# A change to a kernel

A Trainium2 kernel in Tile for eight cores. Each change is traced through the code before it is run; then its result is given, and at the end why.

## The inputs

From the reference program:

~~~python
D_MODEL = 1024
BATCH = 1
SEQ = 1024
DEPTH = 1
HEAD_DIM = 64
A_HEADS = 4
A_VDIM = 2 * HEAD_DIM
B_HEADS = 8
B_KV_HEADS = 2
B_WINDOW = 128
C_HEADS = 8
C_KV_HEADS = 2
CMP_BLOCK = 32
CMP_STRIDE = 16
CMP_HIDDEN = 256
SEL_BLOCK = 64
N_SELECT = 16
C_WINDOW = 512
MIX_WIDTH = B_HEADS * HEAD_DIM
N_BRANCH = 3
D_FF = 4 * D_MODEL
NUM_BUCKETS = 32
MAX_DISTANCE = 128
TOTAL_HEADS = A_HEADS + B_HEADS + C_HEADS
Q_BLOCK = 128
SEL_Q_BLOCK = 64
NEG_INF = -1e30
FORCE_BONUS = 1e4
EPS = 1e-6
SPLIT_SIZES = (
    A_HEADS * 2 * HEAD_DIM,
    A_HEADS * 2 * HEAD_DIM,
    A_HEADS * A_VDIM,
    B_HEADS * HEAD_DIM,
    B_KV_HEADS * HEAD_DIM,
    B_KV_HEADS * HEAD_DIM,
    C_HEADS * HEAD_DIM,
    6 * C_KV_HEADS * HEAD_DIM,
    C_HEADS * 3,
    N_BRANCH * D_MODEL,
)
IN_COLS = sum(SPLIT_SIZES)
kernel_name = 'hybrid_gated_diffattn_swa_nsa'
_drawn_inputs = setup_float32
def setup_float32(seed: int = 0) -> dict:
    key = jax.random.key(0)
    ks = jax.random.split(key, 17)
    def nrm(k, shape, scale):
        return jax.random.normal(k, shape, jnp.float32) * scale
    return {
        'x': nrm(ks[0], (BATCH, SEQ, D_MODEL), 1.0),
        'w_in': nrm(ks[1], (DEPTH, D_MODEL, IN_COLS), D_MODEL ** -0.5),
        'qk_gain': 1.0 + nrm(ks[2], (DEPTH, 8, HEAD_DIM), 0.1),
        'diff_lambda': nrm(ks[3], (DEPTH, 4, HEAD_DIM), 0.1),
        'diff_subln': 1.0 + nrm(ks[4], (DEPTH, A_VDIM), 0.1),
        'sinks': nrm(ks[5], (DEPTH, B_HEADS), 0.5),
        'cmp_pos': nrm(ks[6], (DEPTH, 2, CMP_BLOCK, HEAD_DIM), 0.5),
        'cmp_w1': nrm(ks[7], (DEPTH, 2, CMP_BLOCK * HEAD_DIM, CMP_HIDDEN), (CMP_BLOCK * HEAD_DIM) ** -0.5),
        'cmp_w2': nrm(ks[8], (DEPTH, 2, CMP_HIDDEN, HEAD_DIM), CMP_HIDDEN ** -0.5),
        'w_branch': nrm(ks[9], (DEPTH, N_BRANCH, MIX_WIDTH, D_MODEL), MIX_WIDTH ** -0.5),
        'w_out': nrm(ks[10], (DEPTH, D_MODEL, D_MODEL), D_MODEL ** -0.5),
        'norm_mix': 1.0 + nrm(ks[11], (DEPTH, D_MODEL), 0.1),
        'norm_mlp': 1.0 + nrm(ks[12], (DEPTH, D_MODEL), 0.1),
        'w_up': nrm(ks[13], (DEPTH, D_MODEL, D_FF), D_MODEL ** -0.5),
        'w_down': nrm(ks[14], (DEPTH, D_FF, D_MODEL), D_FF ** -0.5),
        'rel_bias': nrm(ks[15], (NUM_BUCKETS, TOTAL_HEADS), 0.5),
    }
def setup_float32(seed=0):
    import zlib
    import numpy as np
    out = dict(_drawn_inputs(seed))
    spreads = {}
    factors = {'diff_lambda': 8.0, 'sinks': 8.0}
    for name, (base, spread) in spreads.items():
        noise = np.random.default_rng([zlib.crc32(name.encode()), seed]).standard_normal(out[name].shape)
        drawn = base * np.exp(spread * noise) if base else spread * noise
        out[name] = __import__('jax').numpy.asarray(drawn.astype(out[name].dtype))
    for name, factor in factors.items():
        out[name] = (out[name] * factor).astype(out[name].dtype)
    return out
def setup_inputs():
    return {k: jnp.asarray(v).astype(jnp.bfloat16) for k, v in setup_float32(0).items()}
~~~

## The kernel

This version passes the check below. Parts that the changes do not touch are left out, as marked.

~~~python
import contextlib
import math
import ml_dtypes
import numpy as np
import concourse.bass as bass
import concourse.tile as tile
from concourse import mybir
BF = mybir.dt.bfloat16
F32 = mybir.dt.float32
ALU = mybir.AluOpType
ACT = mybir.ActivationFunctionType
AX = mybir.AxisListType
GROUPS = [list(range(8))]
NEG = -1e30
EPS = 1e-6
LAM_INIT = 0.8 - 0.6 * math.exp(0.0)
VOFF = 640
F1 = 640 + 328
VA, VB, VS, VW, VG = VOFF, VOFF + 129, VOFF + 194, VOFF + 259, VOFF + 324
SAFE = 60.0
def input_shard_spec():
    return {"x": (None, ("core_a", "core_b", "hbm"), None)}
def _bucket(n):
    n = np.maximum(n, 0)
    nf = np.maximum(n, 1).astype(np.float32)
    large = 16 + (np.log(nf / np.float32(16)) / np.float32(math.log(8.0)) * 16).astype(np.int32)
    return np.where(n < 16, n, np.minimum(large, 31))
def _constants():
    c = np.zeros((128, 1536), np.float32)
    c[:, 0:128] = np.eye(128)
    c[:, 128:256] = np.eye(128)[::-1]
    r = np.arange(128)[:, None]
    k = np.arange(128)[None, :]
    c[:, 256:384] = np.where(r >= k, NEG, 0.0)
    u = np.arange(119)[None, :] - 56
    c[:, 384:503] = np.where(16 * u <= r - 31, 0.0, NEG)
    c[:, 503] = (np.arange(128) >= 31).astype(np.float32)
    t = np.arange(1024)[None, :]
    c[:, 512:1536] = np.where(16 * r + 31 <= t, 0.0, NEG)
    return c
def _onehot():
    dist = np.arange(384) - 127
    b = _bucket(dist)
    out = np.zeros((33, 2, 384), np.float32)
    for j in range(383):
        for s in range(2):
            if not (dist[j] >= 0 and (s == 0 or dist[j] < 128)):
                out[32, s, j] = 1.0
                continue
            out[b[j], s, j] += 1.0
            if s == 0:
                out[31, s, j] -= 1.0
    return out.reshape(33, 768)
def _bc(ap, shape):
    return ap.broadcast_to(list(shape))
def kernel(tc, ins, outs):
    nc = tc.nc
    out = outs[0]
    pid = nc.gpsimd.partition_id()
    x = ins["x"][0]
    w_in = ins["w_in"][0].rearrange("(k p) c -> p k c", p=128)
    cdram = nc.inline_tensor(_constants().astype(ml_dtypes.bfloat16), name="consts")
    odram = nc.inline_tensor(_onehot().astype(ml_dtypes.bfloat16), name="onehot")
    gdram = nc.dram_tensor("gband", [40, 384], BF)
    es = contextlib.ExitStack()
    with es:
        cp = es.enter_context(tc.sbuf_pool(name="const", bufs=1))
        wp = es.enter_context(tc.sbuf_pool(name="weights", bufs=8))
        big = es.enter_context(tc.sbuf_pool(name="big", bufs=1))
        wk = es.enter_context(tc.sbuf_pool(name="work", bufs=2))
        sm = es.enter_context(tc.sbuf_pool(name="small", bufs=4))
        ps_s = es.enter_context(tc.psum_pool(name="ps_s", bufs=3))
        ps_o = es.enter_context(tc.psum_pool(name="ps_o", bufs=2))
        def S():
            return ps_s.tile([128, 1024], F32, name="s", tag="s")
        def T():
            return ps_s.tile([128, 1024], BF, name="t", tag="s")
        def O():
            return ps_o.tile([128, 512], F32, name="o")
        xt = big.tile([128, 1024], BF, name="xt")
        nc.sync.dma_start(out=xt[:], in_=x)
        def wload(src, n=512):
            t = wp.tile([128, 8, 512], BF, name="w")
            if src.shape[1] == 4:
                nc.sync.dma_start(out=t[:].rearrange("p (k a) c -> p k (a c)", a=2), in_=src)
            else:
                nc.sync.dma_start(out=t[:, :, 0:n], in_=src)
            return t
        gld = nc.gpsimd.dma_start
        cst = cp.tile([128, 1536], BF, name="cst")
        gmix = cp.tile([128, 1024], BF, name="gmix")
        gld(out=gmix[:], in_=ins["norm_mix"][0:1, :].broadcast_to([128, 1024]))
        gld(out=cst[:], in_=cdram[:, :])
        gains = cp.tile([128, 8, 64], BF, name="gains")
        gld(out=gains[:], in_=ins["qk_gain"][0:1].broadcast_to([128, 8, 64]))
        ident = cst[:, 0:128]
        anti = cst[:, 128:256]
        qkv_cols = [(0, 512), (512, 512), (1024, 512), (1536, 512), (2048, 256), (2304, 512), (2816, 512), (3328, 280)]
        wq = [wload(w_in[:, :, c0:c0 + n], n) for c0, n in qkv_cols]
        ohm = cp.tile([33, 768], BF, name="ohm")
        gld(out=ohm[:], in_=odram[:, :])
        rb = cp.tile([33, 20], BF, name="rb")
        nc.vector.memset(rb[:], NEG)
        gld(out=rb[0:32, :], in_=ins["rel_bias"][:, :])
        prm = cp.tile([1, 648], BF, name="prm")
        gld(out=prm[:, 0:640], in_=ins["rel_bias"][:, :].rearrange("a b -> (a b)").unsqueeze(0))
        gld(out=prm[:, 640:648], in_=ins["sinks"][0:1, :])
        cpos = cp.tile([32, 2, 64], BF, name="cpos")
        gld(out=cpos[:], in_=ins["cmp_pos"][0].rearrange("a b c -> b a c"))
        cw2 = cp.tile([128, 2, 2, 64], BF, name="cw2")
        gld(out=cw2[:], in_=ins["cmp_w2"][0].rearrange("a (k p) d -> p a k d", p=128))
        dlam = cp.tile([128, 4, 64], BF, name="dlam")
        gld(out=dlam[:], in_=ins["diff_lambda"][0:1].broadcast_to([128, 4, 64]))
        subln = cp.tile([128, 128], BF, name="subln")
        gld(out=subln[:], in_=ins["diff_subln"][0:1].broadcast_to([128, 128]))
        gmlp = cp.tile([128, 1024], BF, name="gmlp")
        gld(out=gmlp[:], in_=ins["norm_mlp"][0:1].broadcast_to([128, 1024]))
        sink = cp.tile([128, 1], BF, name="sink")
        nc.gpsimd.dma_start(out=sink[:], in_=ins["sinks"][0:1, bass.ds(pid, 1)].broadcast_to([128, 1]))
        wm = [wload(w_in[:, :, 3608 + 512 * i:3608 + 512 * (i + 1)]) for i in range(2)]
        cw1 = []
        for hv in range(2):
            t = big.tile([128, 16, 256], BF, name=f"cw1{hv}", tag=f"e{hv}")
            for a in range(2):
                nc.sync.dma_start(out=t[a * 64:(a + 1) * 64], in_=ins["cmp_w1"][0, a, hv * 1024:(hv + 1) * 1024].rearrange("(j d) h -> d j h", d=64))
            cw1.append(t)
        wm += [wload(w_in[:, :, 3608 + 512 * i:3608 + 512 * (i + 1)]) for i in range(2, 6)]
        def rstd_of(ss, n, d, tag):
            ms = sm.tile([128, n], F32, name="ms" + tag)
            nc.vector.tensor_scalar(out=ms[:], in0=ss, scalar1=1.0 / d, scalar2=EPS, op0=ALU.mult, op1=ALU.add)
            sd = sm.tile([128, n], F32, name="sd" + tag)
            nc.scalar.activation(sd[:], ms[:], ACT.Sqrt)
            rs = sm.tile([128, n], F32, name="rs" + tag)
            nc.vector.reciprocal(rs[:], sd[:])
            return rs
        def rms_T(src, g, tag):
            junk = wk.tile([128, 1024], BF, name="junk", tag="h")
            ss = sm.tile([128, 1], F32, name="ss")
            nc.scalar.activation(junk[:], src, ACT.Square, accum_out=ss[:])
            rs = rstd_of(ss[:], 1, 1024, "x")
            h = wk.tile([128, 1024], BF, name="h", tag="h")
            nc.vector.scalar_tensor_tensor(out=h[:], in0=src, scalar=rs[:], in1=g, op0=ALU.mult, op1=ALU.mult)
            pt = T()
            for k in range(8):
                nc.tensor.transpose(pt[:, k * 128:(k + 1) * 128], h[:, k * 128:(k + 1) * 128], ident)
            hT = big.tile([128, 8, 128], BF, name="hT" + tag, tag={"a": "hTa", "b": "ptc"}[tag])
            nc.vector.tensor_copy(hT[:].rearrange("p a b -> p (a b)"), pt[:])
            return hT
        hT = rms_T(xt[:], gmix[:], "a")
        band = cp.tile([20, 2, 384], BF, name="band")
        for s in range(2):
            pb = O()
            nc.tensor.matmul(pb[0:20, 0:384], rb[:], ohm[:, s * 384:(s + 1) * 384], start=True, stop=True)
            nc.vector.tensor_copy(band[:, s, :], pb[0:20, 0:384])
        gld(out=gdram[:, :].rearrange("(h s) u -> h s u", s=2), in_=band[:])
        hank = []
        for nm, row in (("hA", (pid // 2) * 2), ("hB", (pid + 4) * 2 + 1), ("hC", (pid + 12) * 2)):
            t = cp.tile([128, 256], BF, name=nm)
            g0 = gdram[bass.ds(row, 1), 0:256]
            gld(out=t[:], in_=bass.AP(g0.tensor, g0.offset, [[1, 128], [1, 256]]))
            hank.append(t)
        hA, hB, hC = hank
        gcomb = cp.tile([128, 5, 64], F32, name="gcomb")
        for i, (a, b) in enumerate(((0, 1), (2, 3), (4, 5), (4, 6), (4, 7))):
            nc.vector.scalar_tensor_tensor(out=gcomb[:, i, :], in0=gains[:, a, :], scalar=0.125, in1=gains[:, b, :], op0=ALU.mult, op1=ALU.mult)
        bnd = sm.tile([1, 4], F32, name="bnd")
        nc.vector.tensor_reduce(bnd[:, 0:1], gcomb[0:1].rearrange("p a b -> p (a b)"), AX.X, ALU.max, apply_absolute_value=True)
        nc.vector.tensor_reduce(bnd[:, 1:2], prm[:, 0:640], AX.X, ALU.max, apply_absolute_value=True)
        nc.vector.tensor_reduce(bnd[:, 2:3], prm[:, 640:648], AX.X, ALU.max, apply_absolute_value=True)
        nc.vector.tensor_scalar(out=bnd[:, 0:1], in0=bnd[:, 0:1], scalar1=64.5, scalar2=None, op0=ALU.mult)
        nc.vector.scalar_tensor_tensor(out=bnd[:, 0:1], in0=bnd[:, 1:2], scalar=2.0, in1=bnd[:, 0:1], op0=ALU.mult, op1=ALU.add)
        nc.vector.tensor_tensor(bnd[:, 0:1], bnd[:, 0:1], bnd[:, 2:3], ALU.max)
        flag = cp.tile([1, 1], mybir.dt.int32, name="flag")
        nc.vector.tensor_scalar(out=flag[:], in0=bnd[:, 0:1], scalar1=SAFE, scalar2=None, op0=ALU.is_le)
        def proj(w, n):
            p = S()
            for k in range(8):
                nc.tensor.matmul(p[:, 0:n], hT[:, k, :], w[:, k, 0:n], start=(k == 0), stop=(k == 7))
            return p
        src1 = big.tile([128, 8, F1], BF, name="src1", tag="src1")
        stgt = big.tile([128, 3, 8, 128], BF, name="stgt", tag="z1")
        stg = [stgt[:, i] for i in range(3)]
        stk = big.tile([128, 2, 2, 128], BF, name="stk")
        def head_rstd(p, nh, tag):
            sq = wk.tile([128, 512], F32, name="sq", tag="sq", bufs=3)
            nc.scalar.activation(sq[:, 0:nh * 64], p, ACT.Square)
            ss = sm.tile([128, 8], F32, name="ssq")
            nc.vector.tensor_reduce(ss[:, 0:nh], sq[:, 0:nh * 64].rearrange("p (h d) -> p h d", d=64), AX.X, ALU.add)
            return rstd_of(ss[:, 0:nh], nh, 64, "q")
        def qnorm(p, nh, dst, gi):
            rs = head_rstd(p, nh, "q")
            pv = p.rearrange("p (h d) -> p h d", d=64)
            rb_ = _bc(rs[:].unsqueeze(2), [128, nh, 64])
            if gi is None:
                nc.vector.tensor_tensor(dst, pv, rb_, ALU.mult)
            else:
                t = wk.tile([128, 8, 64], BF, name="kn", tag="kn")
                nc.vector.tensor_tensor(t[:, 0:nh], pv, rb_, ALU.mult)
                return t
            return None
        def gmul(eng, dst, t, gi, shape):
            eng.tensor_tensor(dst, t, _bc(gcomb[:, gi, :].unsqueeze(1), shape), ALU.mult)
        p = proj(wq[0], 512)
# ... lines 204 to 233 left out
        cgt = wk.tile([128, 24], F32, name="cgt")
# ... lines 235 to 244 left out
        pt = T()
        for a in range(2):
            for g in range(2):
                j = a * 2 + g
                nc.tensor.transpose(pt[:, j * 128:(j + 1) * 128], stk[:, a, g, :], ident)
        for a in range(2):
            for g in range(2):
                j = a * 2 + g
                e = nc.vector.tensor_copy if g else nc.scalar.copy
                e(src1[:, g * 4:(g + 1) * 4, 384 + a * 128:512 + a * 128], _bc(pt[:, j * 128:(j + 1) * 128].unsqueeze(1), [128, 4, 128]))
        dst1 = big.tile([128, 8, F1], BF, name="dst1")
        def a2a(dst, src, f):
            with tc.collective(replica_groups=GROUPS, shared_outs=[dst[:]], sems=1) as cc:
                inc = cc.remote_dma_broadcast_einops(dst[:], src[:], remote_sem=cc.sems[0], rearrange="R p S f -> S p R f")
                cc.wait_inc(cc.sems[0], inc, acquire=[dst[:]])
        a2a(dst1, src1, F1)
        gate = big.tile([128, 3072], BF, name="gate", tag="gate")
        def mgate(i):
            p = proj(wm[i], 512)
            th = wk.tile([128, 512], BF, name="th")
            nc.scalar.activation(th[:], p[:, 0:512], ACT.Tanh, scale=0.5)
            nc.vector.tensor_scalar(out=gate[:, i * 512:(i + 1) * 512], in0=th[:], scalar1=1.0, scalar2=0.5, op0=ALU.add, op1=ALU.mult)
        for i in range(2):
            mgate(i)
        wb = [wload(ins["w_branch"][0, n].rearrange("(k p) c -> p k c", p=128)) for n in range(3)]
        wo = [wload(ins["w_out"][0].rearrange("(k p) c -> p k c", p=128)[:, :, i * 512:(i + 1) * 512]) for i in range(2)]
        pposT = T()
        nc.tensor.transpose(pposT[:, 0:32], cpos[:].rearrange("p a d -> p (a d)"), cst[0:32, 0:32])
        posT = cp.tile([128, 32], BF, name="posT")
        nc.vector.tensor_copy(posT[:], pposT[:, 0:32])
        xc = big.tile([128, 32, 64], BF, name="xc", tag="m4")
        raw = big.tile([128, 16, 64], BF, name="raw", tag="m2")
        nc.vector.tensor_copy(raw[:].rearrange("p j (r n) -> p r n j", n=8), dst1[:, :, 512:640].rearrange("p r (n j) -> p r n j", j=16))
        for hf in range(2):
            nc.vector.tensor_tensor(
                xc[:, hf * 16:(hf + 1) * 16, 0:63], raw[:, :, hf:hf + 63],
                _bc(posT[:, hf * 16:(hf + 1) * 16].unsqueeze(2), [128, 16, 63]), ALU.add)
        vc = cp.tile([64, 65], BF, name="vc")
        nc.vector.memset(vc[:], 1.0)
        kcT = cp.tile([64, 64], BF, name="kcT")
        mhalf = cp.tile([128, 8], F32, name="mhalf")
        nc.vector.memset(mhalf[:], -0.5)
        src2 = big.tile([128, 8, 256], BF, name="src2")
        def compress():
            u = wk.tile([128, 4, 64], F32, name="gu", tag="kn0", bufs=1)
            for a in range(2):
                po = O()
                for hf in range(2):
                    for j in range(32):
                        nc.tensor.matmul(po[:, hf * 64:hf * 64 + 63], cw1[j // 16][a * 64:(a + 1) * 64, j % 16, hf * 128:(hf + 1) * 128],
                                         xc[a * 64:(a + 1) * 64, j, 0:63], start=(j == 0), stop=(j == 31))
                nc.vector.tensor_copy(u[:, 2 * a:2 * a + 2, 0:63], po[:, 0:128].rearrange("p (h n) -> p h n", n=64)[:, :, 0:63])
            uv = u[:, :, 0:63]
            u2 = wk.tile([128, 4, 64], F32, name="gu2", tag="kn1", bufs=2)
            u3 = wk.tile([128, 4, 64], F32, name="gu3", tag="kn1", bufs=2)
            gel = wk.tile([128, 4, 64], BF, name="gel", bufs=1)
            nc.vector.tensor_tensor(u2[:, :, 0:63], uv, uv, ALU.mult)
            nc.vector.tensor_scalar(out=u2[:, :, 0:63], in0=u2[:, :, 0:63], scalar1=0.044715, scalar2=1.0, op0=ALU.mult, op1=ALU.add)
            nc.vector.tensor_tensor(u3[:, :, 0:63], u2[:, :, 0:63], uv, ALU.mult)
            nc.scalar.activation(u3[:, :, 0:63], u3[:, :, 0:63], ACT.Tanh, scale=math.sqrt(2.0 / math.pi))
            nc.vector.scalar_tensor_tensor(out=gel[:, :, 0:63], in0=u3[:, :, 0:63], scalar=1.0, in1=uv, op0=ALU.add, op1=ALU.mult)
            pk = O()
            for a in range(2):
                for hf in range(2):
                    nc.tensor.matmul(pk[0:63, a * 64:(a + 1) * 64], gel[:, 2 * a + hf, 0:63], cw2[:, a, hf, :], start=(hf == 0), stop=(hf == 1))
            kcv = wk.tile([64, 128], F32, name="kcv", bufs=1)
            nc.vector.tensor_scalar_mul(kcv[0:63, :], pk[0:63, 0:128], 0.5)
            nc.vector.tensor_copy(vc[0:63, 0:64], kcv[0:63, 64:128])
            ksq = wk.tile([64, 64], F32, name="ksq", bufs=1)
            kss = sm.tile([64, 1], F32, name="kss")
            nc.scalar.activation(ksq[0:63, :], kcv[0:63, 0:64], ACT.Square, accum_out=kss[0:63, :])
            nc.vector.tensor_scalar(out=kss[0:63, :], in0=kss[0:63, :], scalar1=1.0 / 64, scalar2=EPS, op0=ALU.mult, op1=ALU.add)
            krs = sm.tile([64, 1], F32, name="krs")
            nc.gpsimd.tensor_tensor(krs[0:63, :], kss[0:63, :], mhalf[0:63, 0:1], ALU.pow)
            kcn = wk.tile([64, 64], BF, name="kcn", bufs=1)
            nc.vector.scalar_tensor_tensor(out=kcn[0:63, :], in0=kcv[0:63, 0:64], scalar=krs[0:63, :], in1=gcomb[0:63, 2, :], op0=ALU.mult, op1=ALU.mult)
            pt = T()
            nc.tensor.transpose(pt[0:64, 0:63], kcn[0:63, :], cst[0:63, 0:63])
            nc.vector.tensor_copy(kcT[:, 0:63], pt[0:64, 0:63])
        def attend_plain():
            esk = sm.tile([128, 5], F32, name="esk")
            nc.vector.memset(esk[:], 0.0)
            nc.vector.memset(esk[:, 2:3], 1e-35)
            nc.scalar.activation(esk[:, 1:2], sink[:], ACT.Exp)
            kinds = {"A": (0, 0, 1, hA, 8), "B": (64, 0, 1, hB, 2), "S": (0, 2, 3, hC, 8), "W": (64, 2, 3, hC, 5)}
            where = {}
            def step(j, segs):
                sp = S()
                off = 0
                mm = []
                for kind, kb in segs:
                    row, qt, kt, hk, span = kinds[kind]
                    q1 = min(8, kb + span)
                    c = off
                    for q in range(kb, q1 if kb < 7 or kind in "AS" else kb):
                        where[kind, kb, q] = (j, off + (q - kb) * 128)
                    def pieces(n):
                        r = []
                        o = off
                        while o < off + n * 128:
                            e = min(off + n * 128, (o // 512 + 1) * 512)
                            r.append((o, e))
                            o = e
                        return r
                    n = q1 - kb
                    if kb == 7 and kind == "W":
                        for k_ in ("W", "B"):
                            where[k_, 7, 7] = (j, 256 + 128 * (k_ == "B"))
                        off = 512
                    for o, e in pieces(n):
                        qa = kb + (o - off) // 128
                        qe = kb + (e - off) // 128
                        mm.append((sp[:, o:e], dst1[row:row + 64, kb, kt * 128:(kt + 1) * 128], dst1[row:row + 64, qa:qe, qt * 128:(qt + 1) * 128], True))
                    for o, e in pieces(min(n, 2)):
                        mm.append((sp[:, o:e], anti, hk[:, o - off:e - off], False))
                    if kind == "W" and n == 5:
                        mm.append((sp[:, off + 512:off + 640], cst[:, 256:384], ident, False))
                    off += n * 128
                for i_, (o_, l_, r_, first) in enumerate(mm):
                    nc.tensor.matmul(o_, l_, r_, start=first, stop=True, skip_group_check=True)
                src = sp[:, 0:off]
                if segs[0] == ("A", 7):
                    off = 512
                    src = sp[:].rearrange("p (a b) -> p a b", a=2)[:, :, 0:256]
                if j <= 7:
                    pt = ptall[:, pto[0]:pto[0] + off]
                    pto[0] += off
                else:
                    pt = big.tile([128, off], BF, name=f"pt{j}", tag=f"pt{j}")[:]
                nc.scalar.activation(pt if off != 512 or segs[0][1] != 7 else pt.rearrange("p (a b) -> p a b", a=2), src, ACT.Exp)
                pts[j] = pt
            pts = {}
            pto = [0]
            ptall = big.tile([128, 8 * F1], BF, name="ptall", tag="src1")
            plan = [[("A", 0)], [("S", 0)], [("W", 0), ("B", 0)]]
            for kb in (1, 2, 3):
                plan += [[("A", kb)], [("S", kb)], [("W", kb), ("B", kb)]]
            for kb in (4, 5):
                plan += [[("A", kb), ("S", kb)], [("W", kb), ("B", kb)]]
            for kb in (6, 7):
                plan += [[("A", kb), ("S", kb), ("W", kb), ("B", kb)]]
            done = 0
            def finish_block(i):
                po = O()
                for kind, lo, c0, v0, dv in (("A", 0, 0, VA, 129), ("B", max(0, i - 1), 129, VB, 65), ("S", 0, 259, VS, 65), ("W", max(0, i - 4), 324, VW, 65)):
                    for kb in range(lo, i + 1):
                        j, c = where[kind, kb, i]
                        nc.tensor.matmul(po[:, c0:c0 + dv], pts[j][:, c:c + 128], dst1[:, kb, v0:v0 + dv], start=(kb == lo), stop=(kb == i), skip_group_check=True)
                nc.tensor.matmul(po[:, 194:259], ptc[0:63, i * 128:(i + 1) * 128], vc[0:63, :], start=True, stop=True, skip_group_check=True)
                rs = sm.tile([128, 5], F32, name="rs5")
                nc.vector.tensor_tensor(rs[:], po[:, 128:389:65], esk[:], ALU.add)
                nc.vector.reciprocal(rs[:], rs[:])
                nc.vector.tensor_tensor(rs[:, 2:5], rs[:, 2:5], dst1[:, i, VG:VG + 3], ALU.mult)
                nc.vector.tensor_scalar_mul(src2[:, i, 0:128], po[:, 0:128], rs[:, 0:1])
                nc.vector.tensor_scalar_mul(src2[:, i, 128:192], po[:, 129:193], rs[:, 1:2])
                acc = wk.tile([128, 64], F32, name="acc")
                nc.vector.tensor_scalar_mul(acc[:], po[:, 194:258], rs[:, 2:3])
                nc.vector.scalar_tensor_tensor(out=acc[:], in0=po[:, 259:323], scalar=rs[:, 3:4], in1=acc[:], op0=ALU.mult, op1=ALU.add)
                nc.vector.scalar_tensor_tensor(out=src2[:, i, 192:256], in0=po[:, 324:388], scalar=rs[:, 4:5], in1=acc[:], op0=ALU.mult, op1=ALU.add)
            for j, segs in enumerate(plan):
                step(j, segs)
                if j == 1:
                    compress()
                if j == 3:
                    sp = S()
                    for h in range(2):
                        o_ = sp[0:63, h * 512:(h + 1) * 512]
                        nc.tensor.matmul(o_, kcT[:, 0:63], dst1[0:64, h * 4:(h + 1) * 4, 256:384], start=True, stop=False, skip_group_check=True)
                        nc.tensor.matmul(o_, ident[0:63, 0:63], cst[0:63, 512 + h * 512:1024 + h * 512], start=False, stop=True, skip_group_check=True)
                    ptc = big.tile([64, 1024], BF, name="ptc", tag="ptc")
                    nc.scalar.activation(ptc[0:63, :], sp[0:63, :], ACT.Exp)
                while j >= 5 and all((k_, done, done) in where for k_ in "ASWB") and done < 8:
                    finish_block(done)
                    done += 1
            for i in range(2, 6):
                mgate(i)
        def attend_max():
            compress()
            def scores(i, qrow, qt, krow, kt, lo, hk, far_mask):
                nk = (i + 1 - lo) * 128
                sp = S()
                q = dst1[qrow:qrow + 64, i, qt * 128:(qt + 1) * 128]
                mm = []
                for b0 in range(lo, i + 1, 4):
                    b1 = min(b0 + 4, i + 1)
                    c0 = (b0 - lo) * 128
                    mm.append((sp[:, c0:c0 + (b1 - b0) * 128], q, dst1[krow:krow + 64, b0:b1, kt * 128:(kt + 1) * 128], c0 // 512))
                for kb in (i - 1, i):
# ... lines 433 to 435 left out
                    hcol = 128 if kb == i - 1 else 0
                    mm.append((sp[:, c0:c0 + 128], hk[:, hcol:hcol + 128], anti, c0 // 512))
                if far_mask:
                    mm.append((sp[:, 0:128], ident, cst[:, 256:384], 0))
                mm.sort(key=lambda m: m[3])
                for j, (o_, l_, r_, bank) in enumerate(mm):
                    first = j == 0 or mm[j - 1][3] != bank
                    last = j == len(mm) - 1 or mm[j + 1][3] != bank
                    nc.tensor.matmul(o_, l_, r_, start=first, stop=last, skip_group_check=True)
                return sp, nk
            def softmax_pv(sp, nk, vfn, dv, extra_max=None):
                nm = sm.tile([128, 1], F32, name="nm")
                nc.vector.tensor_reduce(nm[:], sp[:, 0:nk], AX.X, ALU.max, negate=True)
                if extra_max is not None:
                    nc.vector.tensor_tensor(nm[:], nm[:], extra_max, ALU.min)
                pr = big.tile([128, 1024], BF, name="pr", tag="pt12")
                rs = sm.tile([128, 1], F32, name="rsum")
                nc.scalar.activation(pr[:, 0:nk], sp[:, 0:nk], ACT.Exp, bias=nm[:], accum_out=rs[:])
                pt = T()
                nb = (nk + 127) // 128
                for b in range(nb):
                    w = min(128, nk - b * 128)
                    nc.tensor.transpose(pt[0:w, b * 128:(b + 1) * 128], pr[:, b * 128:b * 128 + w], ident)
                pT = big.tile([128, 1024], BF, name="pT", tag="pt16")
                w = min(128, nk)
                nc.vector.tensor_copy(pT[0:w, 0:nb * 128], pt[0:w, 0:nb * 128])
                po = O()
                for b in range(nb):
                    nc.tensor.matmul(po[:, 0:dv], pT[0:w, b * 128:(b + 1) * 128], vfn(b), start=(b == 0), stop=(b == nb - 1))
                return po, rs, nm
            nsink = cp.tile([128, 1], F32, name="nsink")
            nc.vector.tensor_scalar_mul(nsink[:], sink[:], -1.0)
            for i in range(8):
                sp, nk = scores(i, 0, 0, 0, 1, 0, hA, False)
                po, rs, _ = softmax_pv(sp, nk, lambda b: dst1[:, b, VA:VA + 128], 128)
                ri = sm.tile([128, 1], F32, name="ri")
                nc.vector.reciprocal(ri[:], rs[:])
                nc.vector.tensor_scalar_mul(src2[:, i, 0:128], po[:, 0:128], ri[:])
                lo = max(0, i - 1)
                sp, nk = scores(i, 64, 0, 64, 1, lo, hB, False)
                po, rs, nm = softmax_pv(sp, nk, lambda b: dst1[:, lo + b, VB:VB + 64], 64, nsink[:])
                es_ = sm.tile([128, 1], F32, name="es")
                nc.scalar.activation(es_[:], sink[:], ACT.Exp, bias=nm[:])
                nc.vector.tensor_tensor(es_[:], es_[:], rs[:], ALU.add)
                ri = sm.tile([128, 1], F32, name="ri")
                nc.vector.reciprocal(ri[:], es_[:])
                nc.vector.tensor_scalar_mul(src2[:, i, 128:192], po[:, 0:64], ri[:])
                gt = sm.tile([128, 3], F32, name="gt")
# ... lines 484 to 488 left out
                ri = sm.tile([128, 1], F32, name="ri")
# ... lines 490 to 493 left out
                acc = wk.tile([128, 64], F32, name="acc")
# ... lines 495 to 497 left out
                ri = sm.tile([128, 1], F32, name="ri")
# ... lines 499 to 504 left out
                ri = sm.tile([128, 1], F32, name="ri")
# ... lines 506 to 514 left out
        dst2 = big.tile([128, 8, 256], BF, name="dst2")
# ... lines 516 to 518 left out
        lt = wk.tile([128, 2, 64], F32, name="lt", bufs=1)
        lv = dlam[:].rearrange("p (a b) d -> p a b d", b=2)
        nc.vector.tensor_tensor(lt[:], lv[:, :, 0, :], lv[:, :, 1, :], ALU.mult)
        ls = sm.tile([128, 2], F32, name="ls")
        nc.vector.tensor_reduce(ls[:], lt[:], AX.X, ALU.add)
        nc.scalar.activation(ls[:], ls[:], ACT.Exp)
        nlam = cp.tile([128, 1], F32, name="nlam")
        nc.vector.tensor_tensor(nlam[:], ls[:, 1:2], ls[:, 0:1], ALU.subtract)
        nc.vector.tensor_scalar_add(nlam[:], nlam[:], -LAM_INIT)
        mix = big.tile([128, 12, 128], BF, name="mix", tag="z1")
        oa = wk.tile([128, 4, 128], F32, name="oa", tag="sq", bufs=3)
        d2 = dst2[:].rearrange("p (h c) f -> p h c f", c=2)
        nc.vector.scalar_tensor_tensor(out=oa[:], in0=d2[:, :, 1, 0:128], scalar=nlam[:], in1=d2[:, :, 0, 0:128], op0=ALU.mult, op1=ALU.add)
        osq = wk.tile([128, 4, 128], F32, name="osq", tag="sq", bufs=3)
        nc.scalar.activation(osq[:], oa[:], ACT.Square)
        oss = sm.tile([128, 4], F32, name="oss")
        nc.vector.tensor_reduce(oss[:], osq[:], AX.X, ALU.add)
        nc.vector.tensor_scalar(out=oss[:], in0=oss[:], scalar1=1.0 / 128, scalar2=EPS, op0=ALU.mult, op1=ALU.add)
        ors = sm.tile([128, 4], F32, name="ors")
# ... lines 538 to 543 left out
        mixT = big.tile([128, 12, 128], BF, name="mixT")
# ... lines 545 to 549 left out
        y = big.tile([128, 1024], F32, name="y", tag="m4")
        yb = wk.tile([128, 1024], BF, name="yb", tag="h")
        for n in range(3):
# ... lines 553 to 556 left out
            for hf in range(2):
# ... lines 558 to 561 left out
                else:
                    t = wk.tile([128, 512], F32, name="yt", tag="sq", bufs=3)
                    nc.vector.tensor_tensor(t[:], p[:, c], g_, ALU.mult)
                    nc.vector.tensor_tensor((y if n == 1 else yb)[:, c], t[:], y[:, c], ALU.add)
        pt = T()
        for k in range(8):
            nc.tensor.transpose(pt[:, k * 128:(k + 1) * 128], yb[:, k * 128:(k + 1) * 128], ident)
        yT = big.tile([128, 8, 128], BF, name="yT", tag="m2")
        nc.vector.tensor_copy(yT[:].rearrange("p a b -> p (a b)"), pt[:])
        x2 = big.tile([128, 1024], F32, name="x2")
        p = S()
        for hf in range(2):
# ... lines 574 to 578 left out
        aT = big.tile([128, 32, 128], BF, name="aT", tag="gate")
        for i in range(8):
# ... lines 581 to 584 left out
            rl = wk.tile([128, 512], BF, name="rl", tag="th")
# ... lines 586 to 588 left out
        for hf in range(2):
# ... lines 590 to 593 left out
            fin = big.tile([128, 512], BF, name=f"fin{hf}", tag=f"pt{9 + hf}")
            nc.vector.tensor_tensor(fin[:], pf[:], x2[:, c], ALU.add)
            ev = big.tile([128, 8, 512], BF, name=f"every{hf}", tag=f"e{hf}")
# ... lines 597 to 601 left out
~~~

## The check

Each version is built for the chip and then run in the instruction-level simulator with its race detector on. The run must end, and the outputs must be finite and agree with the reference within bounds. A version can fail by a data race, a semaphore race, a deadlock, NaN or inf, wrong values, a read of memory that it has not written, or a refusal by the build. The simulator fills memory that was never written with NaN and refuses most reads of bytes that still belong to an earlier tile. Tile gives a tile its slot at its first write; tiles of one tag take their slots in the order in which the code first writes them, while other ready work may be reordered; a deadlock over slots is found when the kernel is built.

## Change 1, to the kernel above

~~~diff
--- before.py
+++ after.py
@@ -26,7 +26,7 @@
     large = 16 + (np.log(nf / np.float32(16)) / np.float32(math.log(8.0)) * 16).astype(np.int32)
     return np.where(n < 16, n, np.minimum(large, 31))
 def _constants():
-    c = np.zeros((128, 1536), np.float32)
+    c = np.zeros((128, 1792), np.float32)
     c[:, 0:128] = np.eye(128)
     c[:, 128:256] = np.eye(128)[::-1]
     r = np.arange(128)[:, None]
@@ -36,7 +36,8 @@
     c[:, 384:503] = np.where(16 * u <= r - 31, 0.0, NEG)
     c[:, 503] = (np.arange(128) >= 31).astype(np.float32)
     t = np.arange(1024)[None, :]
-    c[:, 512:1536] = np.where(16 * r + 31 <= t, 0.0, NEG)
+    c[:, 512:1536] = (16 * r + 31 <= t).astype(np.float32)
+    c[:, 1536:1664] = (k < r).astype(np.float32)
     return c
 def _onehot():
     dist = np.arange(384) - 127
@@ -86,17 +87,19 @@
             else:
                 nc.sync.dma_start(out=t[:, :, 0:n], in_=src)
             return t
-        gld = nc.gpsimd.dma_start
-        cst = cp.tile([128, 1536], BF, name="cst")
+        gld = nc.sync.dma_start
         gmix = cp.tile([128, 1024], BF, name="gmix")
         gld(out=gmix[:], in_=ins["norm_mix"][0:1, :].broadcast_to([128, 1024]))
-        gld(out=cst[:], in_=cdram[:, :])
-        gains = cp.tile([128, 8, 64], BF, name="gains")
-        gld(out=gains[:], in_=ins["qk_gain"][0:1].broadcast_to([128, 8, 64]))
+        cst = cp.tile([128, 1792], BF, name="cst")
+        gld(out=cst[:, 0:128], in_=cdram[:, 0:128])
         ident = cst[:, 0:128]
         anti = cst[:, 128:256]
         qkv_cols = [(0, 512), (512, 512), (1024, 512), (1536, 512), (2048, 256), (2304, 512), (2816, 512), (3328, 280)]
-        wq = [wload(w_in[:, :, c0:c0 + n], n) for c0, n in qkv_cols]
+        wq = [wload(w_in[:, :, c0:c0 + n], n) for c0, n in qkv_cols[0:2]]
+        gains = cp.tile([128, 8, 64], BF, name="gains")
+        gld(out=gains[:], in_=ins["qk_gain"][0:1].broadcast_to([128, 8, 64]))
+        wq += [wload(w_in[:, :, c0:c0 + n], n) for c0, n in qkv_cols[2:5]]
+        gld(out=cst[:, 128:1792], in_=cdram[:, 128:1792])
         ohm = cp.tile([33, 768], BF, name="ohm")
         gld(out=ohm[:], in_=odram[:, :])
         rb = cp.tile([33, 20], BF, name="rb")
@@ -117,6 +120,7 @@
         gld(out=gmlp[:], in_=ins["norm_mlp"][0:1].broadcast_to([128, 1024]))
         sink = cp.tile([128, 1], BF, name="sink")
         nc.gpsimd.dma_start(out=sink[:], in_=ins["sinks"][0:1, bass.ds(pid, 1)].broadcast_to([128, 1]))
+        wq += [wload(w_in[:, :, c0:c0 + n], n) for c0, n in qkv_cols[5:8]]
         wm = [wload(w_in[:, :, 3608 + 512 * i:3608 + 512 * (i + 1)]) for i in range(2)]
         cw1 = []
         for hv in range(2):
@@ -147,19 +151,6 @@
             nc.vector.tensor_copy(hT[:].rearrange("p a b -> p (a b)"), pt[:])
             return hT
         hT = rms_T(xt[:], gmix[:], "a")
-        band = cp.tile([20, 2, 384], BF, name="band")
-        for s in range(2):
-            pb = O()
-            nc.tensor.matmul(pb[0:20, 0:384], rb[:], ohm[:, s * 384:(s + 1) * 384], start=True, stop=True)
-            nc.vector.tensor_copy(band[:, s, :], pb[0:20, 0:384])
-        gld(out=gdram[:, :].rearrange("(h s) u -> h s u", s=2), in_=band[:])
-        hank = []
-        for nm, row in (("hA", (pid // 2) * 2), ("hB", (pid + 4) * 2 + 1), ("hC", (pid + 12) * 2)):
-            t = cp.tile([128, 256], BF, name=nm)
-            g0 = gdram[bass.ds(row, 1), 0:256]
-            gld(out=t[:], in_=bass.AP(g0.tensor, g0.offset, [[1, 128], [1, 256]]))
-            hank.append(t)
-        hA, hB, hC = hank
         gcomb = cp.tile([128, 5, 64], F32, name="gcomb")
         for i, (a, b) in enumerate(((0, 1), (2, 3), (4, 5), (4, 6), (4, 7))):
             nc.vector.scalar_tensor_tensor(out=gcomb[:, i, :], in0=gains[:, a, :], scalar=0.125, in1=gains[:, b, :], op0=ALU.mult, op1=ALU.mult)
@@ -258,6 +249,27 @@
                 inc = cc.remote_dma_broadcast_einops(dst[:], src[:], remote_sem=cc.sems[0], rearrange="R p S f -> S p R f")
                 cc.wait_inc(cc.sems[0], inc, acquire=[dst[:]])
         a2a(dst1, src1, F1)
+        band = cp.tile([20, 2, 384], BF, name="band")
+        for s in range(2):
+            pb = O()
+            nc.tensor.matmul(pb[0:20, 0:384], rb[:], ohm[:, s * 384:(s + 1) * 384], start=True, stop=True)
+            nc.vector.tensor_copy(band[:, s, :], pb[0:20, 0:384])
+        nc.gpsimd.dma_start(out=gdram[:, :].rearrange("(h s) u -> h s u", s=2), in_=band[:])
+        hank = []
+        for nm, row in (("hA", (pid // 2) * 2), ("hB", (pid + 4) * 2 + 1), ("hC", (pid + 12) * 2)):
+            t = cp.tile([128, 256], BF, name=nm)
+            g0 = gdram[bass.ds(row, 1), 0:256]
+            nc.gpsimd.dma_start(out=t[:], in_=bass.AP(g0.tensor, g0.offset, [[1, 128], [1, 256]]))
+            hank.append(t)
+        hA, hB, hC = hank
+        ebs = []
+        for nm, hk in zip("ABC", hank):
+            pb = O()
+            nc.tensor.matmul(pb[:, 0:256], anti, hk[:], start=True, stop=True)
+            eb = cp.tile([128, 256], BF, name="eb" + nm)
+            nc.scalar.activation(eb[:], pb[:, 0:256], ACT.Exp)
+            ebs.append(eb)
+        eA, eB, eC = ebs
         gate = big.tile([128, 3072], BF, name="gate", tag="gate")
         def mgate(i):
             p = proj(wm[i], 512)
@@ -287,13 +299,14 @@
         src2 = big.tile([128, 8, 256], BF, name="src2")
         def compress():
             u = wk.tile([128, 4, 64], F32, name="gu", tag="kn0", bufs=1)
+            pos_ = [O(), O()]
+            for hf in range(2):
+                for jj in range(32):
+                    for a in range(2):
+                        nc.tensor.matmul(pos_[a][:, hf * 64:hf * 64 + 63], cw1[jj // 16][a * 64:(a + 1) * 64, jj % 16, hf * 128:(hf + 1) * 128],
+                                         xc[a * 64:(a + 1) * 64, jj, 0:63], start=(jj == 0), stop=(jj == 31))
             for a in range(2):
-                po = O()
-                for hf in range(2):
-                    for j in range(32):
-                        nc.tensor.matmul(po[:, hf * 64:hf * 64 + 63], cw1[j // 16][a * 64:(a + 1) * 64, j % 16, hf * 128:(hf + 1) * 128],
-                                         xc[a * 64:(a + 1) * 64, j, 0:63], start=(j == 0), stop=(j == 31))
-                nc.vector.tensor_copy(u[:, 2 * a:2 * a + 2, 0:63], po[:, 0:128].rearrange("p (h n) -> p h n", n=64)[:, :, 0:63])
+                nc.vector.tensor_copy(u[:, 2 * a:2 * a + 2, 0:63], pos_[a][:, 0:128].rearrange("p (h n) -> p h n", n=64)[:, :, 0:63])
             uv = u[:, :, 0:63]
             u2 = wk.tile([128, 4, 64], F32, name="gu2", tag="kn1", bufs=2)
             u3 = wk.tile([128, 4, 64], F32, name="gu3", tag="kn1", bufs=2)
@@ -326,63 +339,58 @@
             nc.vector.memset(esk[:], 0.0)
             nc.vector.memset(esk[:, 2:3], 1e-35)
             nc.scalar.activation(esk[:, 1:2], sink[:], ACT.Exp)
-            kinds = {"A": (0, 0, 1, hA, 8), "B": (64, 0, 1, hB, 2), "S": (0, 2, 3, hC, 8), "W": (64, 2, 3, hC, 5)}
+            kinds = {"A": (0, 0, 1, eA, 8), "B": (64, 0, 1, eB, 2), "S": (0, 2, 3, eC, 8), "W": (64, 2, 3, eC, 5)}
             where = {}
             def step(j, segs):
                 sp = S()
                 off = 0
                 mm = []
+                band = []
                 for kind, kb in segs:
-                    row, qt, kt, hk, span = kinds[kind]
-                    q1 = min(8, kb + span)
-                    c = off
-                    for q in range(kb, q1 if kb < 7 or kind in "AS" else kb):
-                        where[kind, kb, q] = (j, off + (q - kb) * 128)
-                    def pieces(n):
-                        r = []
-                        o = off
-                        while o < off + n * 128:
-                            e = min(off + n * 128, (o // 512 + 1) * 512)
-                            r.append((o, e))
-                            o = e
-                        return r
-                    n = q1 - kb
-                    if kb == 7 and kind == "W":
-                        for k_ in ("W", "B"):
-                            where[k_, 7, 7] = (j, 256 + 128 * (k_ == "B"))
-                        off = 512
-                    for o, e in pieces(n):
+                    row, qt, kt, eb, span = kinds[kind]
+                    n = min(8, kb + span) - kb
+                    for q in range(n):
+                        where[kind, kb, kb + q] = (j, off + q * 128)
+                    band.append((off, min(n, 2) * 128, eb[:, 0:min(n, 2) * 128]))
+                    if kind == "W" and n == 5:
+                        band.append((off + 512, 128, cst[:, 1536:1664]))
+                    o = off
+                    while o < off + n * 128:
+                        e = min(off + n * 128, (o // 512 + 1) * 512)
                         qa = kb + (o - off) // 128
                         qe = kb + (e - off) // 128
-                        mm.append((sp[:, o:e], dst1[row:row + 64, kb, kt * 128:(kt + 1) * 128], dst1[row:row + 64, qa:qe, qt * 128:(qt + 1) * 128], True))
-                    for o, e in pieces(min(n, 2)):
-                        mm.append((sp[:, o:e], anti, hk[:, o - off:e - off], False))
-                    if kind == "W" and n == 5:
-                        mm.append((sp[:, off + 512:off + 640], cst[:, 256:384], ident, False))
+                        mm.append((sp[:, o:e], dst1[row:row + 64, kb, kt * 128:(kt + 1) * 128], dst1[row:row + 64, qa:qe, qt * 128:(qt + 1) * 128]))
+                        o = e
                     off += n * 128
-                for i_, (o_, l_, r_, first) in enumerate(mm):
-                    nc.tensor.matmul(o_, l_, r_, start=first, stop=True, skip_group_check=True)
-                src = sp[:, 0:off]
-                if segs[0] == ("A", 7):
-                    off = 512
-                    src = sp[:].rearrange("p (a b) -> p a b", a=2)[:, :, 0:256]
-                if j <= 7:
-                    pt = ptall[:, pto[0]:pto[0] + off]
-                    pto[0] += off
-                else:
-                    pt = big.tile([128, off], BF, name=f"pt{j}", tag=f"pt{j}")[:]
-                nc.scalar.activation(pt if off != 512 or segs[0][1] != 7 else pt.rearrange("p (a b) -> p a b", a=2), src, ACT.Exp)
-                pts[j] = pt
+                def post():
+                    if j in inall:
+                        pt = ptall[:, pto[0]:pto[0] + off]
+                        pto[0] += off
+                    else:
+                        pt = big.tile([128, off], BF, name=f"pt{j}", tag=f"pt{j}")[:]
+                    nc.scalar.activation(pt, sp[:, 0:off], ACT.Exp)
+                    for o, n, eb in band:
+                        nc.vector.tensor_tensor(pt[:, o:o + n], pt[:, o:o + n], eb, ALU.mult)
+                    pts[j] = pt
+                return mm, post
+            def run(steps):
+                made = [step(j, segs) for j, segs in steps]
+                for x in range(4):
+                    for mm, _ in made:
+                        if x < len(mm):
+                            o_, l_, r_ = mm[x]
+                            nc.tensor.matmul(o_, l_, r_, start=True, stop=True, skip_group_check=True)
+                for _, post in made:
+                    post()
             pts = {}
             pto = [0]
             ptall = big.tile([128, 8 * F1], BF, name="ptall", tag="src1")
-            plan = [[("A", 0)], [("S", 0)], [("W", 0), ("B", 0)]]
-            for kb in (1, 2, 3):
-                plan += [[("A", kb)], [("S", kb)], [("W", kb), ("B", kb)]]
-            for kb in (4, 5):
-                plan += [[("A", kb), ("S", kb)], [("W", kb), ("B", kb)]]
-            for kb in (6, 7):
-                plan += [[("A", kb), ("S", kb), ("W", kb), ("B", kb)]]
+            inall = (0, 1, 2, 3, 4, 5, 6, 7)
+            plan = []
+            for kb in range(4):
+                plan += [[[("A", kb)], [("W", kb), ("B", kb)]], [[("S", kb)]]]
+            for kb in range(4, 8):
+                plan += [[[("A", kb), ("S", kb)], [("W", kb), ("B", kb)]]]
             done = 0
             def finish_block(i):
                 po = O()
@@ -401,19 +409,20 @@
                 nc.vector.tensor_scalar_mul(acc[:], po[:, 194:258], rs[:, 2:3])
                 nc.vector.scalar_tensor_tensor(out=acc[:], in0=po[:, 259:323], scalar=rs[:, 3:4], in1=acc[:], op0=ALU.mult, op1=ALU.add)
                 nc.vector.scalar_tensor_tensor(out=src2[:, i, 192:256], in0=po[:, 324:388], scalar=rs[:, 4:5], in1=acc[:], op0=ALU.mult, op1=ALU.add)
-            for j, segs in enumerate(plan):
-                step(j, segs)
-                if j == 1:
+            j = 0
+            for grp in plan:
+                run([(j + x, segs) for x, segs in enumerate(grp)])
+                j += len(grp)
+                if j == 3:
                     compress()
-                if j == 3:
+                if j == 5:
                     sp = S()
                     for h in range(2):
-                        o_ = sp[0:63, h * 512:(h + 1) * 512]
-                        nc.tensor.matmul(o_, kcT[:, 0:63], dst1[0:64, h * 4:(h + 1) * 4, 256:384], start=True, stop=False, skip_group_check=True)
-                        nc.tensor.matmul(o_, ident[0:63, 0:63], cst[0:63, 512 + h * 512:1024 + h * 512], start=False, stop=True, skip_group_check=True)
+                        nc.tensor.matmul(sp[0:63, h * 512:(h + 1) * 512], kcT[:, 0:63], dst1[0:64, h * 4:(h + 1) * 4, 256:384], start=True, stop=True, skip_group_check=True)
                     ptc = big.tile([64, 1024], BF, name="ptc", tag="ptc")
                     nc.scalar.activation(ptc[0:63, :], sp[0:63, :], ACT.Exp)
-                while j >= 5 and all((k_, done, done) in where for k_ in "ASWB") and done < 8:
+                    nc.vector.tensor_tensor(ptc[0:63, :], ptc[0:63, :], cst[0:63, 512:1536], ALU.mult)
+                while j >= 6 and done < 8 and all((k_, done, done) in where for k_ in "ASWB"):
                     finish_block(done)
                     done += 1
             for i in range(2, 6):
@@ -448,7 +457,7 @@
                 nc.vector.tensor_reduce(nm[:], sp[:, 0:nk], AX.X, ALU.max, negate=True)
                 if extra_max is not None:
                     nc.vector.tensor_tensor(nm[:], nm[:], extra_max, ALU.min)
-                pr = big.tile([128, 1024], BF, name="pr", tag="pt12")
+                pr = big.tile([128, 1024], BF, name="pr", tag="pt10")
                 rs = sm.tile([128, 1], F32, name="rsum")
                 nc.scalar.activation(pr[:, 0:nk], sp[:, 0:nk], ACT.Exp, bias=nm[:], accum_out=rs[:])
                 pt = T()
@@ -456,7 +465,7 @@
                 for b in range(nb):
                     w = min(128, nk - b * 128)
                     nc.tensor.transpose(pt[0:w, b * 128:(b + 1) * 128], pr[:, b * 128:b * 128 + w], ident)
-                pT = big.tile([128, 1024], BF, name="pT", tag="pt16")
+                pT = big.tile([128, 1024], BF, name="pT", tag="pt12")
                 w = min(128, nk)
                 nc.vector.tensor_copy(pT[0:w, 0:nb * 128], pt[0:w, 0:nb * 128])
                 po = O()
~~~

### Trace

1. The diff, hunk by hunk.
   - `_constants`: 1536 to 1792 columns; 512:1536 becomes a 0/1 mask; 1536:1664 is `(k < r)`.
   - Loads: `gld` moves from the gpsimd queue to the sync queue; `cst` is written in two parts; `wq` is loaded as 2, 3 and 3.
   - `band`, `gdram` and `hank` move after `a2a(dst1, src1, F1)`; three `eb` tiles are added in `cp`, through `O()`.
   - `compress`: two `O()` tiles, interleaved over `a`.
   - `attend_plain`: masks by multiplication after Exp, grouped steps, tags `pt8` to `pt19`.
   - `attend_max`: `pr` to `pt10`, `pT` to `pt12`.

2. Window mask. The old code added `cst[:, 256:384]` transposed by `ident`, so out[key i, query j] was NEG where j >= i. The new `cst[:, 1536:1664]` keeps `k < r` with r the key partition and k the query column: the same set. The slot is `off + 512` with W at off 0, which is block q = kb+4. This agrees.

3. Band. The old term was `anti` as stationary with `hk` moving, added before Exp. The new `eb` is Exp of the same product, multiplied in over the first `min(n, 2)` blocks. Masked entries are -1e30 in one term and zeros elsewhere, so Exp gives 0. Does an unmasked score overflow? `flag` demands the bound be at most 60, and e^60 is finite in bf16. `ptc` is masked by `cst[0:63, 512:1536]` on the same partitions. A query below 31 sums to zero, and `memset(esk[:, 2:3], 1e-35)` still guards the reciprocal. All `tensor_tensor` operands lie in SBUF from partition 0, so two SBUF inputs start in one quadrant. Values hold up to bf16 rounding.

4. Step numbering. `plan` gives kb 0..3 three steps each (j 0..11) and kb 4..7 two each (12..19). After each group j is 2, 3, 5, 6, 8, 9, 11, 12, 14, 16, 18, 20, so `j == 3` and `j == 5` are both reached and `ptc` exists before the first `finish_block` at j = 6. At j = 6 blocks 0 and 1 have all four kinds in `where`. At the end, kb 7 gives A, S at columns 0 and 128, W, B likewise.

5. Does `for x in range(4)` drop a matmul? W0+B0 has 0:512, 512:640, 640:896: three. A5+S5 has 0:384, 384:512, 512:768: three. A0 has two. The maximum is three, so nothing is dropped.

6. `ptall`: j 0..7 take 1024+896+1024+896+896+896+768+896 = 7296 columns, and it has 8*968 = 7744. It fits. `post` closes over `off`, `sp` and `band`, which keep their final values per call of `step`.

7. PSUM. `ps_s` has 3 slots of two banks and `ps_o` 2 of one: 8 banks. A group holds at most two `S()` tiles, first written in creation order (x = 0 in `made` order). Every score matmul has `start=True` over its own columns and nothing accumulates, so clearing the bank's bits loses nothing. A and S read rows from 0, W and B rows from 64, and each pair has its own tile, so row tiles alternate over different banks. The Trainium skill (PSUM) warns only of different row tiles in one bank. In `compress`, `pos_[0]` and `pos_[1]` are two banks, row 0 and row 64; `pk` waits for a copy to release one. No cycle there.

8. Loads on the sync queue. `gld(out=rb[0:32, :])` waits on the memset of `rb`, which depends on nothing. `wm[0]` waits for the slot of `wq[0]`, whose readers need `hT`, hence `gmix` and `cst[:, 0:128]`; both are issued earlier, and every other `gld` also precedes the `wm` loads. Eight slots hold `wq`, so the last three do not wait. No deadlock appears. These DMAs are plain, without cast, so HWDGE may carry them.

9. The `band` store and `hank` loads stay on gpsimd, in their former order, with the same access patterns; `eb` is written before `attend_plain` reads it, under the names `eA`, `eB`, `eC`. `attend_max` still finds `hA`, `hB` and `hC`. It and `scores` are partly left out; the printed reads of `cst[:, 256:384]` are untouched.

10. Space. The `pt` tags: new 768+640+1024 (`pt10` widened by `pr`)+640+1024+768+768+640+512+512+256+256 = 7808 columns. Old: 896+640+640+896+1024+768+768+640+1024+512 = 7808. No growth there. `cst` grows by 512 bytes and the three `eb` tiles by 1536: 2048 bytes per partition. Is there room?

11. Sum in bytes per partition, tiles padded to 32.
   - const: `cst` 3584, `gmix` 2048, `gains` 1024, `ohm` 1536, `rb` 64, `prm` 1312, `cpos` 256, `cw2` 512, `dlam` 512, `subln` 256, `gmlp` 2048, `sink` 32, `band` 1536, hank 1536, `gcomb` 1280, `flag` 32, `posT` 64, `vc` 160, `kcT` 128, `mhalf` 32, `nsink` 32, `nlam` 32, `eb` 1536: 19552.
   - weights: 8 * 8192 = 65536.
   - big: `xt` 2048, e0 and e1 16384, hTa 2048, ptc 2048, src1 15488, z1 6144, `stk` 1024, `dst1` 15488, gate 8192 (`aT`), m4 4096, m2 2048, `src2` 4096, pt tags 15616, `dst2` 4096, `mixT` 3072, `x2` 4096: 105984.
   - work: h 4096, sq 6144, kn 2048, `cgt` 192, th 2048, kn0 1024, kn1 2048, `gel` 512, `kcv` 512, `ksq` 256, `kcn` 128, `acc` 512, `lt` 512: 20032.
   - small: 21 printed tags * 4 * 32 = 2688.
   The total is 213792.

12. The Trainium skill (SBUF) gives 224 KiB active less 16 KiB of descriptor scratch, about 208 KiB, which is 212992. The old sum is 211744 and fits by 1248; the new exceeds by 800. Does the padding decide it? Without it, small is 1104 and const loses 184, giving 212024, which would fit by 968. Tile pads SBUF tiles, so the padded sum is the better one. Tiles in left-out lines could only raise it, though the limit is stated as approximate.

13. Weighing. Masks, indices, PSUM rotation, queue order and step counts all close. The open place is the 2048 bytes added to a pool set that had about 1.2 KiB left by this count; a shortage would be met first, at the build. The forecast is a refusal for lack of SBUF space, held with moderate confidence because the margin is under 1 KiB either way. If it does fit, a pass is expected, its riskiest new access being the `eb` multiply, closed by step 3.

Verdict before the run: the build refuses it (chance of passing: 45 in 100).

### Result

The version was refused by the build.

~~~text
ValueError: Not enough space for pool "small" with 2.625 kb per partition, max_allocated=0 in MemoryType.SB. There was 1.6875 kb per partition left
Pool allocated at kernel.py:89
~~~

## Trying a fix

Steps 11 and 12 found it: the 2.625 kb are the 2688 bytes of "small", and the 2048 bytes added by `cst` and the `eb` tiles cut the remainder to 1.6875 kb. The repair must free 960 bytes; staging tile `band` permanently holds 1536 in `cp`.

~~~diff
--- before.py
+++ after.py
@@ -250,5 +250,5 @@
                 cc.wait_inc(cc.sems[0], inc, acquire=[dst[:]])
         a2a(dst1, src1, F1)
-        band = cp.tile([20, 2, 384], BF, name="band")
+        band = wk.tile([20, 2, 384], BF, name="band", tag="h")
         for s in range(2):
             pb = O()
~~~

`band` needs 1536 bytes and fits a 2048-byte slot of tag `h`, so that pool does not grow; 3.1875 kb then remain for the 2.625 kb of "small". `junk` and `h` of the first `rms_T` end before `hT`, so `band` can take a slot, and its store to `gdram` frees it before `yb`. No cycle shows. The main risk is a second fault in the masking or the sync-queue loads, which the refusal hid. Chance of passing: 82 in 100.

The patched version passed the check.

The pass confirms that moving `band` to tag `h` closes the shortage, and shows no slot deadlock or wrong mask; the patched version was not run on a chip. The patch cures the fault and keeps the whole change. It gives up a little freedom: `band` shares two slots with `junk`, `h` and `yb`, so a later tile may wait for the store to `gdram`.

## Why change 1 failed

Every SBUF pool has to fit beside the pools entered before it that are still open, here all of them, so the refusal names "small", the last SBUF pool entered, although "small" did not grow. What grew is "const". Before the change the same pool would have found 3776 bytes, 1088 more than it needs, and only that margin protected the kernel. As the build refuses the version, no program exists.

The trace in hindsight. The forecast was right. Step 12 decided it, from the sum in step 11; its choice of the padded count is confirmed by the size that the message gives for "small". False in step 12: "exceeds by 800"; the message gives 2688 - 1728 = 960. So also "fits by 1248": 1088. The printed tiles of the other pools do add up to 211104, so 160 bytes lie in left-out lines or in the approximate limit; no run shows which. Step 13's "about 1.2 KiB left" is likewise nearer 1.1. Steps 9 and 12 lean on left-out lines. The patched version's pass bears out the closing of masks, PSUM slots and queue order.

To carry over. When a change adds or widens tiles in a kernel that nearly fills SBUF, sum every pool, each tag at its largest tile in padded bytes per partition, times its bufs, against the usable size; the pool that is refused may be one the change never touched.
